# A change to a kernel

A Trainium2 kernel in Tile. Each change is traced through the code before it is run; then its result is given, and at the end why.

## The inputs

From the reference program:

~~~python
D_MODEL = 1024
BATCH = 1
SEQ = 2048
DEPTH = 1
D_MIX = D_MODEL
D_SSM = D_MIX // 2
D_CONV = D_MIX - D_SSM
SSM_GROUP = 16
N_SSM_GROUPS = D_SSM // SSM_GROUP
SSM_STATE = 64
CONV_HEAD_DIM = 64
N_CONV_HEADS = D_CONV // CONV_HEAD_DIM
CONV_WIDTH = 3
D_IN_PROJ = D_SSM + 3 * D_CONV
D_FF = 4 * D_MODEL
RMS_EPS = 1e-6
DT_MIN = 1e-3
DT_MAX = 1e-1
kernel_name = "hymba_s5_shortconv_sandwich_block"
_first_inputs = setup_inputs
_narrow_inputs = setup_inputs
~~~

The reference program's inputs, by name, type and shape:

~~~text
x: float32 [1, 2048, 1024]
g_pre_mix: float32 [1, 1024]
w_in: float32 [1, 1024, 2048]
lam_re: float32 [1, 32, 64]
lam_im: float32 [1, 32, 64]
log_dt: float32 [1, 32]
b_re: float32 [1, 32, 64, 16]
b_im: float32 [1, 32, 64, 16]
c_re: float32 [1, 32, 16, 64]
c_im: float32 [1, 32, 16, 64]
d_skip: float32 [1, 32, 16]
w_glu: float32 [1, 512, 512]
conv_w: float32 [1, 3, 512]
g_ssm_out: float32 [1, 512]
g_conv_out: float32 [1, 512]
w_out: float32 [1, 1024, 1024]
g_post_mix: float32 [1, 1024]
g_pre_mlp: float32 [1, 1024]
w_up: float32 [1, 1024, 4096]
w_down: float32 [1, 4096, 1024]
g_post_mlp: float32 [1, 1024]
~~~

## The kernel

This version passes the check below. Parts that the changes do not touch are left out, as marked.

~~~python
import math
from contextlib import ExitStack
import concourse.bass as bass
import concourse.tile as tile
from concourse import mybir
from concourse._compat import with_exitstack
from concourse.masks import make_identity
F32 = mybir.dt.float32
F32R = mybir.dt.float32r
BF16 = mybir.dt.bfloat16
I32 = mybir.dt.int32
AF = mybir.ActivationFunctionType
ALU = mybir.AluOpType
PSUM = bass.MemoryType.PSUM
DRAM = bass.MemoryType.DRAM
P = 128
LINE = 16
D = 1024
L = 2048
DM = 512
NG = 32
NS = 64
GH = 16
DFF = 4096
EPS = 1e-6
TC = 8
NCH = L // TC
BLK = 512
HALF = 1024
CB = BLK // TC
MAGIC = 1.5 * 2.0**23
# ... lines 32 to 34 left out
EXP_C = [1.0 / math.factorial(k) for k in range(1, 8)]
SIN_C = [(-1.0) ** k / math.factorial(2 * k + 1) for k in range(1, 7)]
COS_C = [(-1.0) ** k / math.factorial(2 * k) for k in range(1, 8)]
# ... lines 38 to 41 left out
TWO_PI_BELOW = 6.283185
GELU_A = 1.0 / 0.044715
GELU_S = 2.0 * math.sqrt(2.0 / math.pi) * 0.044715
# ... lines 45 to 74 left out
):
    nc = tc.nc
    V, A, G, T = nc.vector, nc.scalar, nc.gpsimd, nc.tensor
    def mm3(ps, lhs, rhs, start, stop):
        (lh, ll), (rh, rl) = lhs, rhs
        T.matmul(ps, lh, rh, start=start, stop=False)
        T.matmul(ps, lh, rl, start=False, stop=False)
        T.matmul(ps, ll, rh, start=False, stop=stop)
    ctx.enter_context(tc.manual_schedule(engines={mybir.EngineType.PE, mybir.EngineType.Pool}))
    const = ctx.enter_context(tc.tile_pool(name="const", bufs=1))
    dram = ctx.enter_context(tc.tile_pool(name="dram", bufs=1, space=DRAM))
    ident = const.tile([P, P], F32, name="ident")
    make_identity(nc, ident)
    ones = const.tile([P, P], F32, name="ones")
    G.memset(ones, 1.0)
    nhalf = const.tile([P, 8], F32, name="nhalf")
    G.memset(nhalf, -0.5)
    gpm = const.tile([P, 8], F32, name="gpm")
    nc.scalar.dma_start(out=gpm, in_=g_pre_mix)
    warm = const.tile([P, 1], F32, name="warm")
    A.activation(warm, nhalf[:, 0:1], AF.Square)
    rho = const.tile([P, 16], F32, name="rho")
    ztail = const.tile([P, 4, 2], F32, name="ztail")
    G.memset(ztail, 0.0)
    u_d = [dram.tile([8, P, NCH], F32, name=f"u_d{q}") for q in range(4)]
    y_d = [dram.tile([8, P, NCH], F32, name=f"y_d{q}") for q in range(4)]
    yc_d = [dram.tile([P, L], F32, name=f"yc_d{i}") for i in range(4)]
    x1_d = [dram.tile([P, D], F32, name=f"x1_d{t}") for t in range(16)]
    hn_d = [[dram.tile([P, 4, 512], F32, name=f"hn_d{h}{t}") for t in range(4)] for h in range(2)]
    hs_d = [{j: dram.tile([P, 4, 512], F32, name=f"hs_d{h}{j}") for j in (1, 3, 4, 6, 7)} for h in range(2)]
    hid_d = [{j: [dram.tile([P, 512], F32, name=f"hid_d{h}{j}{q}") for q in range(16)] for j in range(1, 8)}
             for h in range(2)]
    def rstd(dst, src, n, inv, tmp):
        G.tensor_scalar(tmp[:, :n], src, inv, EPS, op0=ALU.mult, op1=ALU.add)
        G.tensor_tensor(dst, tmp[:, :n], nhalf[:, :n], op=ALU.pow)
    pa = ExitStack()
    pl = ExitStack()
    prm = pl.enter_context(tc.tile_pool(name="prm", bufs=1, reuse_waits="tile"))
    ssm = pl.enter_context(tc.tile_pool(name="ssm", bufs=1, reuse_waits="tile"))
    act = pa.enter_context(tc.tile_pool(name="act", bufs=1, side="right", reuse_waits="tile"))
    psA = pa.enter_context(tc.tile_pool(name="psA", bufs=1, space=PSUM))
    def ps_tile(tag, shape=(P, BLK)):
        return psA.tile(list(shape), F32, name=tag, bufs={"mm": 4, "S": 1, "Y": 1, "pr": 2}[tag])
    def wrk():
        return act.tile([P, BLK], F32, name="wrk", bufs=6)
    def raw_tile():
        return act.tile([P, BLK], F32, name="raw", bufs=6)
    xt_v = xt.rearrange("(k p) t -> p k t", p=P)
    xb = {}
    rb = act.tile([P, 4, BLK], F32, name="rb", bufs=1)
    sqa = {}
    def load_x_k(blk, k, sums):
        raw = raw_tile()
        nc.sync.dma_start(out=raw, in_=xt_v[:, k, blk * BLK:(blk + 1) * BLK])
        h = act.tile([P, BLK], F32R, name="xh", bufs=16)
        l = act.tile([P, BLK], F32R, name="xl", bufs=16)
        A.activation(h, raw, AF.Copy, scale=gpm[:, k:k + 1])
        V.scalar_tensor_tensor(l, raw, gpm[:, k:k + 1], h.bitcast(F32), op0=ALU.mult, op1=ALU.subtract)
        xb.setdefault(blk, {})[k] = (h, l)
        if sums:
            sum_x_k(blk, k, raw)
        return raw
    def sum_x_k(blk, k, raw):
        if k == 0:
            sqa[blk] = wrk()
            A.activation(sqa[blk], raw, AF.Square)
        else:
            s = wrk()
            A.activation(s, raw, AF.Square)
            (G if blk == 0 else V).tensor_tensor(sqa[blk], sqa[blk], s, op=ALU.add)
    def split(dst_h, dst_l, raw, eng):
        A.activation(dst_h, raw, AF.Copy)
        eng.tensor_tensor(dst_l, raw, dst_h.bitcast(F32), op=ALU.subtract)
    def load_w(src, eng):
        raw = raw_tile()
        nc.sync.dma_start(out=raw, in_=src)
        h = act.tile([P, DM], F32R, name="wh", bufs=8)
        l = act.tile([P, DM], F32R, name="wl", bufs=8)
        split(h, l, raw, eng)
        return h, l
    def load_cv(ct):
        a, b = (load_w(w_cv[ct][:, j, :], V) for j in range(2))
        return [(w[0][:, P * k:P * k + P], w[1][:, P * k:P * k + P]) for w in (a, b) for k in range(4)]
    def proj(ps, w, blk):
        for k in range(8):
            mm3(ps, w[k], xb[blk][k], k == 0, k == 7)
    pss = {}
    def rho_ss(blk):
        p = ps_tile("pr", (P, 4))
        for t in range(4):
            T.matmul(p[:, t:t + 1], sqa[blk][:, t * P:(t + 1) * P], ones[:, 0:1], start=True, stop=True)
        tmp = act.tile([P, 4], F32, name="rtmp", bufs=3)
        V.tensor_scalar(tmp, p, 1.0 / D, EPS, op0=ALU.mult, op1=ALU.add)
        G.tensor_tensor(rho[:, 4 * blk:4 * blk + 4], tmp, nhalf[:, :4], op=ALU.pow)
        rho_dg(blk)
    dgs = {}
    def rho_dg(blk):
        dgs[blk] = []
        for t in range(4):
            dg = act.tile([P, P], F32, name="dg", bufs=4)
            G.tensor_scalar(dg, ident, rho[:, 4 * blk + t:4 * blk + t + 1], 1.0, op0=ALU.mult, op1=ALU.mult)
            dgs[blk].append(dg)
    def rho_bc(blk):
        p = ps_tile("pr")
        for t in range(4):
            T.matmul(p[:, t * P:(t + 1) * P], ones, dgs[blk][t], start=True, stop=True)
        A.activation(rb[:, blk, :], p, AF.Copy)
    def u_out(q, blk, ps):
        ut = wrk().rearrange("p (s c) -> p s c", s=8)
        V.tensor_tensor(ut, ps.rearrange("p (c s) -> p s c", s=8),
                        rb[:, blk, :].rearrange("p (c s) -> p s c", s=8), op=ALU.mult)
        nc.sync.dma_start(out=u_d[q][:, :, blk * CB:(blk + 1) * CB].rearrange("s p c -> p s c"), in_=ut)
    def big():
        return ssm.tile([P, 2, NCH], F32, name="big", bufs=7)
    NP = 48
    def t16(name):
        return prm.tile([P, NP], F32, name=name, tag="pv", bufs=18)
    def tmp16():
        return prm.tile([P, NP], F32, name="ptmp", bufs=8)
    def vexp(dst, src, scale=1.0):
        xs = tmp16()
        V.tensor_scalar(xs, src, scale, 88.7, op0=ALU.mult, op1=ALU.min)
        V.tensor_scalar(xs, xs, -88.0, None, op0=ALU.max)
        k = tmp16()
        V.tensor_scalar(k, xs, 1.0 / math.log(2.0), MAGIC, op0=ALU.mult, op1=ALU.add)
        V.tensor_scalar(k, k, MAGIC, 127.0, op0=ALU.subtract, op1=ALU.min)
# ... lines 201 to 203 left out
        q = tmp16()
        V.tensor_scalar(q, r, EXP_C[6], None, op0=ALU.mult)
        for i in range(5, -1, -1):
            V.scalar_tensor_tensor(q, q, EXP_C[i], r, op0=ALU.add, op1=ALU.mult)
        ki = prm.tile([P, NP], I32, name="ki", bufs=1)
        V.tensor_scalar(ki, k, 127.0, float(2**23), op0=ALU.add, op1=ALU.mult)
        V.scalar_tensor_tensor(dst, q, 1.0, ki.bitcast(F32), op0=ALU.add, op1=ALU.mult)
    pm = {}
    def ssm_params():
        ld = lambda ap, n: cl(ap, n)
        def cl(ap, name, shape=(P, NP)):
            t = prm.tile(list(shape), F32, name=name)
            nc.sync.dma_start(out=t, in_=ap)
            return t
# ... lines 218 to 231 left out
        V.tensor_tensor(lrdt, lr, dt, op=ALU.mult)
        w = t16("w")
        V.tensor_tensor(w, li, dt, op=ALU.mult)
        mag = t16("mag")
        vexp(mag, lrdt)
        r8 = prm.tile([P, NP], F32, name="r8")
        vexp(r8, lrdt, 8.0)
        wh = t16("whi")
        V.tensor_scalar(wh.bitcast(I32), w.bitcast(I32), -4096, None, op0=ALU.bitwise_and)
        wl = t16("wlo")
        V.tensor_tensor(wl, w, wh, op=ALU.subtract)
        t1 = t16("t1")
        V.tensor_scalar(t1, wh, INV_C1, None, op0=ALU.mult)
        n1 = tmp16()
        V.tensor_scalar(n1, t1, MAGIC, MAGIC, op0=ALU.add, op1=ALU.subtract)
        f1 = t16("f1")
        V.tensor_tensor(f1, t1, n1, op=ALU.subtract)
        e = t16("e")
        V.tensor_scalar(e, w, INV_C3, None, op0=ALU.mult)
        V.scalar_tensor_tensor(e, wl, INV_C2, e, op0=ALU.mult, op1=ALU.add)
        V.scalar_tensor_tensor(e, wh, INV_C2, e, op0=ALU.mult, op1=ALU.add)
        V.scalar_tensor_tensor(e, wl, INV_C1, e, op0=ALU.mult, op1=ALU.add)
        al = t16("al")
        n2 = tmp16()
        V.tensor_tensor(al, f1, e, op=ALU.add)
        V.tensor_scalar(n2, al, MAGIC, MAGIC, op0=ALU.add, op1=ALU.subtract)
        V.tensor_tensor(f1, f1, n2, op=ALU.subtract)
        V.tensor_tensor(al, f1, e, op=ALU.add)
        h = t16("h")
        V.tensor_scalar(h, al, math.pi, None, op0=ALU.mult)
        z = t16("z")
        V.tensor_tensor(z, h, h, op=ALU.mult)
        sp = tmp16()
        V.tensor_scalar(sp, z, SIN_C[5], None, op0=ALU.mult)
        for i in range(4, -1, -1):
            V.scalar_tensor_tensor(sp, sp, SIN_C[i], z, op0=ALU.add, op1=ALU.mult)
        sh = t16("sh")
        V.scalar_tensor_tensor(sh, sp, 1.0, h, op0=ALU.add, op1=ALU.mult)
        cp = tmp16()
        V.tensor_scalar(cp, z, COS_C[6], None, op0=ALU.mult)
        for i in range(5, -1, -1):
            V.scalar_tensor_tensor(cp, cp, COS_C[i], z, op0=ALU.add, op1=ALU.mult)
        sn = t16("sn")
        V.scalar_tensor_tensor(sn, cp, 1.0, sh, op0=ALU.add, op1=ALU.mult)
        V.tensor_scalar(sn, sn, 2.0, None, op0=ALU.mult)
        cs = t16("cs")
        V.tensor_tensor(cs, sh, sh, op=ALU.mult)
        V.tensor_scalar(cs, cs, -2.0, 1.0, op0=ALU.mult, op1=ALU.add)
        pr = prm.tile([P, NP, 9], F32, name="powr")
        pi = prm.tile([P, NP, 9], F32, name="powi")
# ... lines 282 to 285 left out
        for m in (1, 2, 4):
# ... lines 287 to 290 left out
            ta = ssm.tile([P, NP, 4], F32, name="ta", tag="big", bufs=7)
            tb = ssm.tile([P, NP, 4], F32, name="tb", tag="big", bufs=7)
# ... lines 293 to 295 left out
            ta = ssm.tile([P, NP, 4], F32, name="ta", tag="big", bufs=7)
            tb = ssm.tile([P, NP, 4], F32, name="tb", tag="big", bufs=7)
# ... lines 298 to 302 left out
        V.tensor_tensor(den, lr, lr, op=ALU.mult)
        V.tensor_tensor(d2, li, li, op=ALU.mult)
        V.tensor_tensor(den, den, d2, op=ALU.add)
        V.reciprocal(den, den)
        nr = t16("nr")
        V.tensor_scalar(nr, pr[:, :, 1], 1.0, None, op0=ALU.subtract)
        ni = pi[:, :, 1]
        cr_ = t16("coefr")
# ... lines 311 to 313 left out
        V.tensor_tensor(ta_, nr, lr, op=ALU.mult)
        V.tensor_tensor(tb_, ni, li, op=ALU.mult)
        V.tensor_tensor(ta_, ta_, tb_, op=ALU.add)
        V.tensor_tensor(cr_, ta_, den, op=ALU.mult)
        tc_ = tmp16()
        td_ = tmp16()
        V.tensor_tensor(tc_, ni, lr, op=ALU.mult)
        V.tensor_tensor(td_, nr, li, op=ALU.mult)
        V.tensor_tensor(tc_, tc_, td_, op=ALU.subtract)
        V.tensor_tensor(ci_, tc_, den, op=ALU.mult)
        yield
        Bbr = prm.tile([P, 16, GH], F32, name="bbr")
        Bbi = prm.tile([P, 16, GH], F32, name="bbi")
        Bs = prm.tile([P, NG, GH], F32, name="bs")
        crb = cr_[:, :16].unsqueeze(2).to_broadcast([P, 16, GH])
        cib = ci_[:, :16].unsqueeze(2).to_broadcast([P, 16, GH])
        tA = ssm.tile([P, NG, GH], F32, name="tA", tag="big", bufs=7)
        tB = ssm.tile([P, NG, GH], F32, name="tB", tag="big", bufs=7)
        a16, b16 = tA[:, :16], tB[:, :16]
        G.tensor_tensor(a16, Br, crb, op=ALU.mult)
        G.tensor_tensor(b16, Bi, cib, op=ALU.mult)
        G.tensor_tensor(Bbr, a16, b16, op=ALU.subtract)
        G.tensor_tensor(a16, Bi, crb, op=ALU.mult)
        G.tensor_tensor(b16, Br, cib, op=ALU.mult)
        G.tensor_tensor(Bbi, a16, b16, op=ALU.add)
# ... lines 339 to 342 left out
        wr = prm.tile([P, 16, 8], F32, name="pwr")
        wi = prm.tile([P, 16, 8], F32, name="pwi")
# ... lines 345 to 347 left out
        pn = prm.tile([P, NG, 9], F32, name="pown")
# ... lines 349 to 353 left out
        n8 = tmp16()
        V.tensor_scalar(f8, f1, 8.0, None, op0=ALU.mult)
        V.tensor_scalar(n8, f8, MAGIC, MAGIC, op0=ALU.add, op1=ALU.subtract)
        V.tensor_tensor(f8, f8, n8, op=ALU.subtract)
        V.tensor_scalar(q1, f8, MAGIC14, MAGIC14, op0=ALU.add, op1=ALU.subtract)
        V.tensor_tensor(q2, f8, q1, op=ALU.subtract)
        V.scalar_tensor_tensor(q2, e, 8.0, q2, op0=ALU.mult, op1=ALU.add)
        io = prm.tile([P, 32], F32, name="iota")
# ... lines 362 to 366 left out
        ang = ssm.tile([P, 16, 32], F32, name="ang", tag="big", bufs=7)
        ang2 = ssm.tile([P, 16, 32], F32, name="ang2", tag="big", bufs=7)
        ang3 = ssm.tile([P, 16, 32], F32, name="ang3", tag="big", bufs=7)
        V.tensor_tensor(ang, iob, q1[:, :16].unsqueeze(2).to_broadcast([P, 16, 32]), op=ALU.mult)
        V.tensor_tensor(ang2, iob, q2[:, :16].unsqueeze(2).to_broadcast([P, 16, 32]), op=ALU.mult)
        V.tensor_tensor(ang3, ang, ang2, op=ALU.add)
        V.tensor_scalar(ang3, ang3, MAGIC, MAGIC, op0=ALU.add, op1=ALU.subtract)
        V.tensor_tensor(ang, ang, ang3, op=ALU.subtract)
        V.tensor_tensor(ang, ang, ang2, op=ALU.add)
        V.tensor_scalar(ang, ang, 0.5, -0.5, op0=ALU.min, op1=ALU.max)
        rs_ = prm.tile([P, 16, 32], F32, name="rots")
        rc_ = prm.tile([P, 16, 32], F32, name="rotc")
        A.activation(rs_, ang, AF.Sin, scale=TWO_PI_BELOW)
        A.activation(ang2, ang, AF.Abs)
        hpi = prm.tile([P, LINE], F32, name="hpi")[:, :1]
        G.memset(hpi, math.pi / 2)
        A.activation(rc_, ang2, AF.Sin, scale=-TWO_PI_BELOW, bias=hpi)
        toep = []
        for i in range(2):
            t = prm.tile([P, 4, P], F32, name=f"toep{i}")
            G.memset(t, 0.0)
            toep.append(t)
        pm.update(r8=r8, Bbr=Bbr, Bbi=Bbi, Bs=Bs, C1=C1, C2=C2, dsk=dsk, wr=wr, wi=wi, pi=pi,
                  pn=pn, rs=rs_, rc=rc_, toep=toep)
    def cmul(eng, dst_r, dst_i, ar, ai, br, bi, shape, tag):
        def tmp():
            return ssm.tile(list(shape), F32, name=tag, bufs=2)
        a, b = tmp(), tmp()
        eng.tensor_tensor(a, ar, br, op=ALU.mult)
        eng.tensor_tensor(b, ai, bi, op=ALU.mult)
        eng.tensor_tensor(dst_r, a, b, op=ALU.subtract)
        a, b = tmp(), tmp()
        eng.tensor_tensor(a, ar, bi, op=ALU.mult)
        eng.tensor_tensor(b, ai, br, op=ALU.mult)
        eng.tensor_tensor(dst_i, a, b, op=ALU.add)
    Wt, Ft, Ut, Tp, Xs, rot = {}, {}, {}, {}, {}, {}
    Gt = {}
    def prep_v(j):
        sh = [P, 8, GH]
        g = [ssm.tile(sh, F32, name=f"G{i}", bufs=2) for i in range(2)]
# ... lines 407 to 413 left out
        f = ssm.tile(sh, F32, name="F", bufs=4)
        fa = ssm.tile(sh, F32, name="ftmp", bufs=1)
        pw = lambda t, o: t[:, o + 2 * j:o + 2 * j + 2, :].unsqueeze(3).to_broadcast(sh)
        cc = lambda t: t[:, 2 * j:2 * j + 2, :].unsqueeze(2).to_broadcast(sh)
        G.tensor_tensor(fa, pw(pm["pn"], 0), cc(pm["C1"]), op=ALU.mult)
        G.tensor_tensor(f, pw(pm["pi"], 16), cc(pm["C2"]), op=ALU.mult)
        G.tensor_tensor(f, fa, f, op=ALU.subtract)
        Ft[j] = f
    def prep_pe(p):
        pt = ps_tile("pr", (P, 4, P))
        W = ssm.tile([P, 4, P], F32, name="W", bufs=2)
# ... lines 425 to 443 left out
    def load_u(p):
        U = ssm.tile([P, 4, NCH], F32, name="U", bufs=2)
        q, g0 = p // 2, 4 * (p % 2)
        uv = u_d[q].rearrange("s (g h) c -> g s h c", h=GH)
        for g in range(4):
            nc.sync.dma_start(out=U[:, g, :], in_=uv[g0 + g])
        Ut[p] = U
    def rotation(j):
        sh = [P, 16, 16]
        t = [ssm.tile(sh, F32, name=f"rot{i}", bufs=2) for i in range(2)]
        lo = lambda n: pm[n][:, j, 0:16].unsqueeze(1).to_broadcast(sh)
        hi = lambda n: pm[n][:, j, 16:32].unsqueeze(2).to_broadcast(sh)
        cmul(G, t[0], t[1], hi("rc"), hi("rs"), lo("rc"), lo("rs"), sh, "rtmp_")
        rot[j] = t
    def ssm_s(j):
        U, W = Ut[j // 2], Wt[j]
        S = ps_tile("S", (P, 2, NCH))
# ... lines 461 to 466 left out
        V.tensor_tensor(tC, S, cs, op=ALU.mult)
        V.tensor_tensor(tS, S, sn, op=ALU.mult)
# ... lines 469 to 476 left out
        V.tensor_tensor(tC, zs, cs, op=ALU.mult)
        V.tensor_tensor(tS, zs, sn, op=ALU.mult)
        X = big()
# ... lines 480 to 484 left out
    def ssm_y(j):
        U, toep, X = Ut[j // 2], Tp[j // 2], Xs[j]
        Y = ps_tile("Y", (P, 2, NCH))
# ... lines 488 to 492 left out
        s = big()
        A.activation(s, Y, AF.Square)
        V.scalar_tensor_tensor(s, s, GELU_A, Y, op0=ALU.add, op1=ALU.mult)
        A.activation(s, s, AF.Sigmoid, scale=GELU_S)
        V.tensor_tensor(s, Y, s, op=ALU.mult)
# ... lines 498 to 502 left out
    for k in range(8):
        raw = load_x_k(2, k, False)
        wu.append(load_w(w_u[k * P:(k + 1) * P, :], V if k % 2 else G))
        sum_x_k(2, k, raw)
    def u_block(blk, kmajor, tags, hooks=()):
        pss = [ps_tile(t) for t in tags]
        wq = lambda k, q: tuple(w[:, q * P:(q + 1) * P] for w in wu[k])
        if kmajor:
            for k in range(8):
# ... lines 512 to 515 left out
            for q in range(4):
                u_out(q, blk, pss[q])
        else:
            for q in range(4):
                for k in range(8):
                    mm3(pss[q], wq(k, q), xb[blk][k], k == 0, k == 7)
                hooks[q]()
                for z in (range(2) if q == 1 else (q,) if q > 1 else ()):
                    u_out(z, blk, pss[z])
    mm4 = ["mm"] * 4
# ... lines 526 to 533 left out
    def u3(q):
        for k in range(8):
            mm3(ps3[q], tuple(w[:, q * P:(q + 1) * P] for w in wu[k]), xb[3][k], k == 0, k == 7)
# ... lines 537 to 552 left out
    cw = const.tile([P, LINE], F32, name="cw")[:, :12].rearrange("p (a b) -> p a b", b=4)
# ... lines 554 to 556 left out
    rho_ss(0)
    u_block(0, False, mm4, [lambda: None, lambda: rho_bc(0), lambda: None, lambda: rho_ss(1)])
    next(params, None)
    prep_v(0)
    prep_v(1)
    cvw = {}
    chunk = {}
    def load_chunk(n):
        i = n % 4
        for g, t in enumerate((i, 8 + i, 4 + i)):
            cvw[n, g] = load_cv(t)
    u_block(1, True, mm4, [lambda: None] * 2 + [lambda: rho_bc(1)])
    load_chunk(0)
    prep_pe(0)
# ... lines 571 to 578 left out
    def pool(name, key, **kw):
        sb[key] = pb.enter_context(tc.tile_pool(name=name, bufs=1, reuse_waits="tile", **kw))
    def mid(name, key, **kw):
        sb[key] = pm_.enter_context(tc.tile_pool(name=name, bufs=1, reuse_waits="tile", **kw))
    def open_left():
        pool("xl", "XL")
        pool("sbw", "W")
        mid("sbl", "L")
    def open_right():
        pool("xr", "XR", side="right")
        mid("sbr", "R", side="right")
    def c8(dt=F32R):
        return sb["XL"].tile([P, 4, 512], dt, name="c8", bufs=4)
    def b8(dt=F32R):
        return sb["XR"].tile([P, 4, 512], dt, name="b8", bufs=14)
    def w2a(dt=F32R):
        return sb["W"].tile([P, 512], dt, name="w2a", bufs=8)
    def s2k():
        return sb["L"].tile([P, 512], F32, name="s2k", bufs=9)
    def r4(name):
        return sb["R"].tile([P, D], F32, name=name, bufs=2)
    def small(name, n, bufs=2):
        return sb["R"].tile([P, LINE], F32, name=name, bufs=bufs)[:, :n]
    def split2(h, l, src, eng):
        raw = s2k()
        nc.sync.dma_start(out=raw, in_=src)
        split(h, l, raw, eng)
    yr, yhl, mh, mc, sqs = {}, {}, {}, {}, {}
    def yprep(blk):
        if blk == 1:
            a, b = c8(), c8()
            hl = [(a[:, q, :], b[:, q, :]) for q in range(4)]
            rs = [t[:, 512 * j:512 * j + 512] for t in (r4("o"), r4("o")) for j in range(2)]
        else:
            hl = [(w2a(), w2a()) for q in range(4)]
            rs = [s2k() for _ in range(4)]
        for q in range(4):
            r = rs[q].rearrange("p (s c) -> p s c", s=8)
            nc.sync.dma_start(out=r, in_=y_d[q][:, :, blk * CB:(blk + 1) * CB].rearrange("s p c -> p s c"))
            nat = lambda t: t.rearrange("p (c s) -> p s c", s=8)
            h, l = hl[q]
            A.activation(nat(h), r, AF.Copy)
            V.tensor_tensor(nat(l), r, nat(h.bitcast(F32)), op=ALU.subtract)
            yr[blk, q] = r
        yhl[blk] = hl
    events = {}
    for j in range(16):
        g = 1 + round(2.6 * j)
        events.setdefault(g, []).append(("S", j))
        events.setdefault(g + 3, []).insert(0, ("Y", j))
        if j % 2 == 0 and j:
            events.setdefault(max(0, g - 4), []).append(("U", j // 2))
            events.setdefault(g - 2, []).append(("P", j // 2))
    def hook(g):
        for kind, j in events.get(g, ()):
            if kind == "U":
                load_u(j)
            elif kind == "P":
                prep_pe(j)
            elif kind == "S":
                ssm_s(j)
                if j + 2 < 16:
                    rotation(j + 2)
                    if j % 2 == 0 and j + 4 < 16:
                        pass
            else:
                ssm_y(j)
                if j + 4 < 16:
                    prep_v(j + 4)
    g = 0
    for n in range(8):
        hf, i = divmod(n, 4)
        for b in range(2):
            blk = 2 * hf + b
            if g == 45:
                pl.close()
                open_left()
                yprep(0)
                gluh, glul = c8(), c8()
                for k in range(4):
                    split2(gluh[:, k, :], glul[:, k, :], w_glu[k * P:(k + 1) * P, :], V)
            r2 = act.tile([P, BLK], F32, name="r2", bufs=2)
            A.activation(r2, rb[:, blk, :], AF.Square)
            ps = ps_tile("mm")
            proj(ps, cvw[n, 0], blk)
            hp = wrk()
            V.tensor_tensor(hp, ps, r2, op=ALU.mult)
            hook(g)
            ps = ps_tile("mm")
            proj(ps, cvw[n, 1], blk)
            zz = act.tile([P, BLK + 2], F32, name="zz", bufs=2)
            G.tensor_copy(zz[:, 0:2], ztail[:, i, :])
            V.tensor_tensor(zz[:, 2:], ps, hp, op=ALU.mult)
            G.tensor_copy(ztail[:, i, :], zz[:, BLK:BLK + 2])
            c = wrk()
            A.activation(c, zz[:, 2:], AF.Copy, scale=cw[:, 2, i:i + 1])
            V.scalar_tensor_tensor(c, zz[:, 1:BLK + 1], cw[:, 1, i:i + 1], c, op0=ALU.mult, op1=ALU.add)
            V.scalar_tensor_tensor(c, zz[:, 0:BLK], cw[:, 0, i:i + 1], c, op0=ALU.mult, op1=ALU.add)
            hook(g + 1)
            ps = ps_tile("mm")
            proj(ps, cvw[n, 2], blk)
            yt = wrk()
            V.tensor_tensor(yt, ps, c, op=ALU.mult)
            nc.sync.dma_start(out=yc_d[i][:, blk * BLK:(blk + 1) * BLK], in_=yt)
            hook(g + 2)
            g += 3
            if b == 0 and n + 1 < 8:
                load_chunk(n + 1)
            if n == 3:
                for k in range(8):
                    load_x_k(2 + b, k, False)
    pa.close()
    open_right()
    psB = pb.enter_context(tc.tile_pool(name="psB", bufs=1, space=PSUM))
    def pst(tag, shape=(P, BLK)):
        return psB.tile(list(shape), F32, name=tag, bufs={"A": 4, "B": 3, "C": 1}[tag])
    gcv = small("gcv", 4, 1)
    nc.sync.dma_start(out=gcv, in_=g_conv)
    def sumsq(blk, br, i, src):
        t = s2k()
        if br:
            A.activation(t, src, AF.Square)
        else:
            G.tensor_tensor(t, src, src, op=ALU.mult)
        if i == 0:
            sqs[blk, br] = t
        else:
            (V if br else G).tensor_tensor(sqs[blk, br], sqs[blk, br], t, op=ALU.add)
    def cprep(blk):
        h, l = (c8(), c8()) if blk % 2 else (b8(), b8())
        mc[blk] = (h, l)
        for i in range(4):
            yc = s2k()
            nc.sync.dma_start(out=yc, in_=yc_d[i][:, blk * BLK:(blk + 1) * BLK])
            A.activation(h[:, i, :], yc, AF.Copy, scale=gcv[:, i:i + 1])
            V.scalar_tensor_tensor(l[:, i, :], yc, gcv[:, i:i + 1], h[:, i, :].bitcast(F32),
                                   op0=ALU.mult, op1=ALU.subtract)
            sumsq(blk, 1, i, yc)
    def glu(blk):
        h, l = b8(), b8()
        mh[blk] = (h, l)
        for m in range(4):
            ps = pst("B")
            for k in range(4):
                mm3(ps, (gluh[:, k, m * P:(m + 1) * P], glul[:, k, m * P:(m + 1) * P]),
                    yhl[blk][k], k == 0, k == 3)
            sg = s2k()
            A.activation(sg, ps, AF.Sigmoid)
            V.tensor_tensor(sg.rearrange("p (c s) -> p c s", s=8),
                            yr[blk, m].rearrange("p s c -> p c s"),
                            sg.rearrange("p (c s) -> p c s", s=8), op=ALU.mult)
            A.activation(h[:, m, :], sg, AF.Copy, scale=gss[:, m:m + 1])
            V.scalar_tensor_tensor(l[:, m, :], sg, gss[:, m:m + 1], h[:, m, :].bitcast(F32),
                                   op0=ALU.mult, op1=ALU.subtract)
            sumsq(blk, 0, m, sg)
            for _ in range(2):
                next(wo_steps, None)
    wo = {}
    def load_wo():
        for h in (1, 0):
            for k in range(4 * h, 4 * h + 4):
                wo[k] = b8()
            for dh in range(2):
                for k in range(4 * h, 4 * h + 4):
                    t = wo[k]
                    split2(t[:, 2 * dh, :], t[:, 2 * dh + 1, :],
                           w_out[k * P:(k + 1) * P, dh * 512:dh * 512 + 512], V if h else G)
                    yield
    rrs = {}
    def norms(blk, br):
        pq = pst("C", (P, 4))
        for t in range(4):
            T.matmul(pq[:, t:t + 1], sqs[blk, br][:, t * P:(t + 1) * P], ones[:, 0:1], start=True, stop=True)
        rr = small(f"rr{br}", 4)
        sr = small("sr", 4)
        rh = rho[:, 4 * blk:4 * blk + 4]
        if br:
            V.tensor_tensor(sr, pq, rh, op=ALU.mult)
            V.tensor_tensor(sr, sr, rh, op=ALU.mult)
            V.tensor_scalar(sr, sr, 1.0 / DM, EPS, op0=ALU.mult, op1=ALU.add)
        else:
            V.tensor_scalar(sr, pq, 1.0 / DM, EPS, op0=ALU.mult, op1=ALU.add)
        G.tensor_tensor(rr, sr, nhalf[:, :4], op=ALU.pow)
        if br:
            V.tensor_tensor(rr, rr, rh, op=ALU.mult)
        rrs[blk, br] = rr
    def junk():
        return sb["R"].tile([P, D], BF16, name="junk", bufs=1)
    def wout(blk, aside=()):
        aside = iter(aside)
        for t in range(4):
            tt = 4 * blk + t
            xx = r4("xx")
            nc.sync.dma_start(out=xx, in_=x[tt * P:(tt + 1) * P, :])
            o = r4("o")
            for br, m in ((1, mc[blk]), (0, mh[blk])):
                for dh in range(2):
                    sl = slice(dh * 512, dh * 512 + 512)
                    ps = pst("A")
                    for k in range(4):
                        w = wo[4 * br + k]
                        mm3(ps, tuple(z[:, k, t * P:(t + 1) * P] for z in m),
                            (w[:, 2 * dh, :], w[:, 2 * dh + 1, :]), k == 0, k == 3)
                    if t == 0 and dh == 0:
                        norms(blk, br)
                    rr = rrs[blk, br]
                    if br:
                        A.activation(o[:, sl], ps, AF.Copy, scale=rr[:, t:t + 1])
                    else:
                        V.scalar_tensor_tensor(o[:, sl], ps, rr[:, t:t + 1], o[:, sl],
                                               op0=ALU.mult, op1=ALU.add)
                    next(aside, None)
            s1 = small("s1", 4)
            A.activation(junk(), o, AF.Square, accum_out=s1[:, 0:1])
            V.tensor_tensor(o, o, gpo, op=ALU.mult)
            rstd(s1[:, 1:2], s1[:, 0:1], 1, 1.0 / D, s1[:, 2:3])
            V.scalar_tensor_tensor(xx, o, s1[:, 1:2], xx, op0=ALU.mult, op1=ALU.add)
            nc.sync.dma_start(out=x1_d[tt], in_=xx)
            s3 = small("s3", 4)
            A.activation(junk(), xx, AF.Square, accum_out=s3[:, 0:1])
            V.tensor_tensor(o, xx, gmb, op=ALU.mult)
            rstd(s3[:, 1:2], s3[:, 0:1], 1, 1.0 / D, s3[:, 2:3])
            V.tensor_scalar(o, o, s3[:, 1:2], None, op0=ALU.mult)
            dst = hn_d[blk // 2][t].rearrange("p (k b) c -> p k b c", b=2)[:, :, blk % 2, :]
            nc.sync.dma_start(out=dst, in_=o.rearrange("p (k c) -> p k c", k=2))
    ORDER = (1, 4, 5, 7, 3, 2, 6)
    LEFT = {1: ((0, 0), 1, (1, 1)), 2: ((1, 0), 1, (1, 1)), 3: ((0, 0),), 4: ((1, 1),), 5: ((0, 0), 1, (0, 1)),
            6: ((1, 0), -1, (0, 0)), 7: ((0, 1), -1, (1, 1))}
    RIGHT = {1: ((0, 0), 1, (1, 1)), 2: ((0, 0),), 3: ((0, 1), -1, (1, 1)), 4: ((1, 0), -1, (0, 0)), 5: ((1, 1),),
             6: ((0, 0), 1, (0, 1)), 7: ((1, 0), 1, (1, 1))}
    pm_op = {1: ALU.add, -1: ALU.subtract}
    def hsum(hf, t, get):
        u, v = get(), get()
        nc.sync.dma_start(out=u, in_=hn_d[hf][t])
        for i, j in enumerate((1, 3, 4, 6, 7)):
            (k0, b0), sign, (k1, b1) = RIGHT[j]
            dst = v[:, i, :] if i < 4 else u[:, 2 * k0 + b0, :]
            V.tensor_tensor(dst, u[:, 2 * k0 + b0, :], u[:, 2 * k1 + b1, :], op=pm_op[sign])
            nc.sync.dma_start(out=hs_d[hf][j][:, t, :], in_=dst)
    X, rows = {}, {}
    def xload(hf, j):
        rows[hf, j] = r = b8(F32)
        if j in hs_d[hf]:
            nc.sync.dma_start(out=r, in_=hs_d[hf][j])
        else:
            ((k, b),) = RIGHT[j]
            for t in range(4):
                nc.sync.dma_start(out=r[:, t, :], in_=hn_d[hf][t][:, 2 * k + b, :])
    def xbuild(hf, j):
        r = rows.pop((hf, j))
        get = c8 if j in ORDER[:4:2] else b8
        h, l = get(), get()
        X[hf, j] = h, l
        for k in range(4):
            pt = pst("B" if k % 4 else "C")
            for t in range(4):
                T.transpose(pt[:, t * P:(t + 1) * P], r[:, t, k * P:(k + 1) * P], ident)
            A.activation(h[:, k, :], pt, AF.Copy)
            V.tensor_tensor(l[:, k, :], pt, h[:, k, :].bitcast(F32), op=ALU.subtract)
            yield
    gss = sb["R"].tile([P, LINE], F32, name="gss", bufs=1)[:, :4]
    nc.sync.dma_start(out=gss, in_=g_ssm)
    yprep(1)
    cprep(0)
    gpo = sb["R"].tile([P, D], F32, name="gp", bufs=1)
    nc.sync.dma_start(out=gpo, in_=g_post_mix.partition_broadcast(P))
    gmb = sb["R"].tile([P, D], F32, name="gm", bufs=1)
    nc.sync.dma_start(out=gmb, in_=g_pre_mlp.partition_broadcast(P))
    wo_steps = load_wo()
    glu(0)
    glu(1)
    for _ in wo_steps:
        pass
    yprep(2)
    NF = DFF // 256
    wraw, W = {}, {}
    def wload(n):
        f = n % NF
        wraw[n] = r = b8(F32)
        for i in range(2):
            nc.sync.dma_start(out=r[:, 2 * i:2 * i + 2, :], in_=w_up[2 * f + i])
    def wprep(n, j, eng=G, tmp=None):
        r = wraw[n]
        q = [r[:, 2 * i + k, :] for i, k in LEFT[j][::2]]
        src = q[0]
        if len(q) > 1:
            src = (tmp or t2)()
            eng.tensor_tensor(src, q[0], q[1], op=pm_op[LEFT[j][1]])
        h, l = (w2a(), w2a()) if j in ORDER[:4] else (w2b(), w2b())
        split(h, l, src, V)
        W[n, j] = h, l
    def first():
        wload(0)
        xload(0, ORDER[0])
        for j in ORDER[:2]:
            for _ in xbuild(0, j):
                yield
            xload(0, ORDER[ORDER.index(j) + 1])
            for i in ORDER[2 * (j == ORDER[1]):][:2]:
                wprep(0, i, V, s2k)
                yield
    wout(0, (cprep(1) for _ in range(1)))
    glu(2)
    yprep(3)
    wout(1, (cprep(2) for _ in range(1)))
    glu(3)
    wout(2, (hsum(0, i // 4 - 1, lambda: c8(F32)) if i % 4 == 3 and i > 3 else None for i in range(16)))
    hsum(0, 3, lambda: c8(F32))
    cprep(3)
    wout(3, first())
    pm_.close()
    mid("sbu", "U")
    def w2b(dt=F32R):
        return sb["U"].tile([P, 512], dt, name="w2b", bufs=8)
    def t2(shape=(P, 512), dt=F32):
        return sb["U"].tile(list(shape), dt, name="t2", bufs=14)
    def square(c):
        A.activation(c, c, AF.Relu)
        A.activation(c, c, AF.Square)
    def product(hf, n, j, st):
        ps = pst("A")
        (wh, wl), (xh, xl) = W.pop((n, j)), X[hf, j]
        for k in range(4):
            sl = slice(k * P, k * P + P)
            mm3(ps, (wh[:, sl], wl[:, sl]), (xh[:, k, :], xl[:, k, :]), k == 0, k == 3)
        if j in (1, 4, 5):
            st["e", j] = e = t2()
        if j == 1:
            A.activation(e, ps, AF.Copy)
        elif j == 4:
            st[0, 0] = c = t2()
            V.tensor_tensor(c, ps, st["e", 1], op=ALU.add)
            A.activation(e, ps, AF.Copy)
        elif j == 5:
            c = st[0, 0]
            V.tensor_tensor(c, c, ps, op=ALU.subtract)
# ... lines 915 to 924 left out
        elif j == 2:
# ... lines 926 to 928 left out
            square(c)
        else:
            c = st[1, 1]
            V.tensor_tensor(c, ps, c, op=ALU.add)
            square(c)
    def hidden(hf, f, st):
        for j in ORDER:
            q = [st[i, b] for b, i in LEFT[j][::2]]
            src = q[0]
            if len(q) > 1:
                src = t2()
                V.tensor_tensor(src, q[0], q[1], op=pm_op[LEFT[j][1]])
            nc.sync.dma_start(out=hid_d[hf][j][f], in_=src)
    wd = w_down.rearrange("(f i p) d -> f i p d", i=2, p=P)
    DORDER = (1, 3, 4, 5, 7, 2, 6)
    todo = [(j, s) for j in DORDER for s in range(8)]
    opnd = {}
    def dload(j, s):
        sides = []
        for side in range(3):
            if side < 2:
                raws = [[(w2b if side else w2a)(F32)] for _ in range(2)]
                for q in range(2):
                    nc.sync.dma_start(out=raws[q][0], in_=hid_d[side][j][2 * s + q])
            else:
                raws = [[t2() for _ in RIGHT[j][::2]] for _ in range(2)]
                for q in range(2):
                    for r, (i, dh) in zip(raws[q], RIGHT[j][::2]):
                        nc.sync.dma_start(out=r, in_=wd[2 * s + q][i][:, dh * 512:dh * 512 + 512])
            sides.append(raws)
        out_ = []
        for side, raws in enumerate(sides):
            t = b8() if side else c8()
            for q, r in enumerate(raws):
                if len(r) > 1:
                    G.tensor_tensor(r[0], r[0], r[1], op=pm_op[RIGHT[j][1]])
                split(t[:, q, :], t[:, 2 + q, :], r[0], V)
            out_.append(t)
        opnd[j, s] = out_
    xload(0, ORDER[3])
    for j in ORDER[4:]:
        wprep(0, j, V)
    builds = [(0, j) for j in ORDER[2:]]
    for hf in range(2):
        for f in range(NF):
            n = hf * NF + f
            last = hf == 0 and f == NF - 1
            if n + 1 < 2 * NF:
                wload(n + 1)
            if last:
                builds = [(1, j) for j in ORDER]
                xload(*builds[0])
                xload(*builds[1])
            st = {}
            for at, j in enumerate(ORDER):
                product(hf, n, j, st)
                if builds and (at or not last):
                    for _ in xbuild(*builds.pop(0)):
                        pass
                    if len(builds) > 1:
                        xload(*builds[1])
                if n + 1 < 2 * NF:
                    wprep(n + 1, j)
                elif at in (4, 5):
                    dload(*todo[at - 4])
            hidden(hf, f, st)
            if n in (2, 4, 6, 8):
                hsum(1, n // 2 - 1, lambda: b8(F32))
    gpl = [t2() for _ in range(2)]
    for c in range(2):
        nc.sync.dma_start(out=gpl[c], in_=g_post_mlp[c * 512:c * 512 + 512].partition_broadcast(P))
    acc8 = [b8(F32) for _ in range(8)]
    def acc(hf, b, t):
        a = acc8[4 * hf + 2 * b + t // 2].rearrange("p a c -> p (a c)")
        return a[:, D * (t % 2):D * (t % 2) + D]
    def add_out(j, hf, t, ps):
        q = lambda b, dh: acc(hf, b, t)[:, dh * 512:dh * 512 + 512]
        put = lambda b, dh: A.activation(q(b, dh), ps, AF.Copy)
        add = lambda b, dh: V.tensor_tensor(q(b, dh), ps, q(b, dh), op=ALU.add)
        sub = lambda b, dh: V.tensor_tensor(q(b, dh), q(b, dh), ps, op=ALU.subtract)
        if j == 1:
            put(0, 0)
            V.tensor_copy(q(1, 1), ps)
        elif j == 3:
            put(0, 1)
            add(1, 1)
        elif j == 4:
            add(0, 0)
            put(1, 0)
        elif j == 5:
            sub(0, 0)
            add(0, 1)
        elif j == 7:
            add(0, 0)
        elif j == 2:
            add(1, 0)
            sub(1, 1)
        else:
            add(1, 1)
    def junk2():
        return t2((P, D), BF16)
    def f4():
        return sb["U"].tile([P, 8], F32, name="f4", bufs=20)
    def x1row(tt):
        xx = [t2() for _ in range(2)]
        for c in range(2):
            nc.sync.dma_start(out=xx[c], in_=x1_d[tt][:, c * 512:c * 512 + 512])
        return xx
    COL = [slice(0, 512), slice(512, 1024)]
    def whole(hf, t):
        tt, a = 8 * hf + t, acc(hf, 0, t)
        xx, s1 = x1row(tt), f4()
        A.activation(junk2(), a, AF.Square, accum_out=s1[:, 0:1])
        rstd(s1[:, 1:2], s1[:, 0:1], 1, 1.0 / D, s1[:, 2:3])
        for c, sl in enumerate(COL):
            V.scalar_tensor_tensor(a[:, sl], a[:, sl], s1[:, 1:2], gpl[c], op0=ALU.mult, op1=ALU.mult)
            V.tensor_tensor(xx[c], xx[c], a[:, sl], op=ALU.add)
            nc.sync.dma_start(out=out[tt * P:(tt + 1) * P, sl], in_=xx[c])
    fin = {}
    def first_half(hf, t):
        a, s1 = acc(hf, 1, t), f4()
        fin[hf, t] = s1
        A.activation(junk2()[:, :512], a[:, :512], AF.Square, accum_out=s1[:, 0:1])
        V.tensor_scalar(s1[:, 0:1], s1[:, 0:1], 1.0 / D, EPS, op0=ALU.mult, op1=ALU.add)
        V.tensor_tensor(a[:, :512], a[:, :512], gpl[0], op=ALU.mult)
    def last_half(hf, t):
        tt, a, s1 = 8 * hf + 4 + t, acc(hf, 1, t), fin[hf, t]
        xx = x1row(tt)
        A.activation(junk2()[:, :512], a[:, 512:], AF.Square, accum_out=s1[:, 1:2])
        V.tensor_tensor(a[:, 512:], a[:, 512:], gpl[1], op=ALU.mult)
        V.tensor_scalar(s1[:, 2:3], s1[:, 1:2], 1.0 / D, s1[:, 0:1], op0=ALU.mult, op1=ALU.add)
        G.tensor_tensor(s1[:, 3:4], s1[:, 2:3], nhalf[:, :1], op=ALU.pow)
        for c, sl in enumerate(COL):
            V.scalar_tensor_tensor(xx[c], a[:, sl], s1[:, 3:4], xx[c], op0=ALU.mult, op1=ALU.add)
            nc.sync.dma_start(out=out[tt * P:(tt + 1) * P, sl], in_=xx[c])
    BANKS = ["A"] * 4 + ["B"] * 3 + ["C"]
    later = []
    for at, (j, s) in enumerate(todo):
        if at + 2 < len(todo):
            dload(*todo[at + 2])
        if s == 0:
            ps = [pst(tag) for tag in BANKS]
        def mms(hf, t, s_, q):
            a, b = opnd[j, s_][hf], opnd[j, s_][2]
            sl = slice(t * P, t * P + P)
            mm3(ps[4 * hf + t], (a[:, q, sl], a[:, 2 + q, sl]), (b[:, q, :], b[:, 2 + q, :]),
                s_ == 0 and q == 0, s_ == 7 and q == 1)
        final = j == DORDER[-1]
        if final and s == 6:
            continue
        if final and s == 7:
            for hf in range(2):
                for t in range(4):
# ... lines 1082 to 1085 left out
                    last_half(hf, t)
            continue
        for hf in range(2):
            for q in range(2):
                for t in range(4):
                    mms(hf, t, s, q)
                    if s == 7 and q == 1:
                        add_out(j, hf, t, ps[4 * hf + t])
                        if j == 7:
                            later.append((whole, hf, t))
                        elif j == 2:
                            later.append((first_half, hf, t))
            if later and s != 7:
                fn, *args = later.pop(0)
                fn(*args)
    pm_.close()
    pb.close()
_ORDER = ["x", "xt", "w_u", "w_cv", "w_glu", "w_out", "w_up", "w_down", "lam_re", "lam_im", "log_dt", "b_re", "b_im",
          "b_ri", "b_ir", "c_ri", "c_ir", "d_skip", "g_pre_mix", "g_ssm", "g_conv", "conv_w", "g_post_mix", "g_pre_mlp",
          "g_post_mlp"]
def _layout(inputs):
    import numpy as np
    v = {k: np.asarray(a)[0] for k, a in inputs.items()}
    ap = lambda a: a.reshape(16, 2, NS, *a.shape[2:]).transpose(1, 2, 0, *range(3, a.ndim + 1)).reshape(P, 16, *a.shape[2:])
    two = lambda a, b: np.concatenate([a, b], 0)
    par = lambda a: np.concatenate([ap(a), two(a.T, a.T)], 1)
    col = lambda a, n: a.reshape(n, P).T
    coltile = lambda w: w.reshape(8, P, -1, P).transpose(2, 1, 0, 3)
    o = {
        "x": v["x"],
# ... lines 1116 to 1123 left out
        "lam_im": par(v["lam_im"]),
        "log_dt": par(np.broadcast_to(v["log_dt"][:, None], (NG, NS))),
        "b_re": ap(v["b_re"]),
        "b_im": ap(v["b_im"]),
# ... lines 1128 to 1141 left out
def kernel(**inputs):
    import concourse.bacc as _bacc
    from concourse.bass_utils import run_bass_kernel_spmd as _run
    nc = _bacc.Bacc("TRN2", target_bir_lowering=False, num_devices=1)
    laid = _layout(inputs)
    arrays, args = {}, []
    for name in _ORDER:
        a = laid[name]
        arrays[f"in_{name}_dram"] = a
        args.append(nc.dram_tensor(f"in_{name}_dram", a.shape, mybir.dt.from_np(a.dtype), kind="ExternalInput").ap())
    args.append(nc.dram_tensor("out_dram", (L, D), F32, kind="ExternalOutput").ap())
# ... lines 1153 to 1157 left out
~~~

## The check

Each version is built for the chip and then run in the instruction-level simulator with its race detector on. The run must end, and the outputs must be finite and agree with the reference within bounds. A version can fail by a data race, a semaphore race, a deadlock, NaN or inf, wrong values, a read of memory that it has not written, or a refusal by the build. The simulator fills memory that was never written with NaN and refuses most reads of bytes that still belong to an earlier tile. Tile gives a tile its slot at its first write; tiles of one tag take their slots in the order in which the code first writes them, while other ready work may be reordered; a deadlock over slots is found when the kernel is built.

## Change 1, to the kernel above

~~~diff
--- before.py
+++ after.py
@@ -1,5 +1,6 @@
 import math
 from contextlib import ExitStack
+from itertools import chain
 import concourse.bass as bass
 import concourse.tile as tile
 from concourse import mybir
@@ -603,6 +604,9 @@
         raw = s2k()
         nc.sync.dma_start(out=raw, in_=src)
         split(h, l, raw, eng)
+    def run(*gens):
+        for _ in chain(*gens):
+            pass
     yr, yhl, mh, mc, sqs = {}, {}, {}, {}, {}
     def yprep(blk):
         if blk == 1:
@@ -613,14 +617,16 @@
             hl = [(w2a(), w2a()) for q in range(4)]
             rs = [s2k() for _ in range(4)]
         for q in range(4):
-            r = rs[q].rearrange("p (s c) -> p s c", s=8)
+            yr[blk, q] = r = rs[q].rearrange("p (s c) -> p s c", s=8)
             nc.sync.dma_start(out=r, in_=y_d[q][:, :, blk * CB:(blk + 1) * CB].rearrange("s p c -> p s c"))
+        yhl[blk] = hl
+        yield
+        for q in range(4):
             nat = lambda t: t.rearrange("p (c s) -> p s c", s=8)
-            h, l = hl[q]
+            (h, l), r = hl[q], yr[blk, q]
             A.activation(nat(h), r, AF.Copy)
             V.tensor_tensor(nat(l), r, nat(h.bitcast(F32)), op=ALU.subtract)
-            yr[blk, q] = r
-        yhl[blk] = hl
+            yield
     events = {}
     for j in range(16):
         g = 1 + round(2.6 * j)
@@ -653,7 +659,7 @@
             if g == 45:
                 pl.close()
                 open_left()
-                yprep(0)
+                run(yprep(0))
                 gluh, glul = c8(), c8()
                 for k in range(4):
                     split2(gluh[:, k, :], glul[:, k, :], w_glu[k * P:(k + 1) * P, :], V)
@@ -707,13 +713,21 @@
     def cprep(blk):
         h, l = (c8(), c8()) if blk % 2 else (b8(), b8())
         mc[blk] = (h, l)
-        for i in range(4):
-            yc = s2k()
-            nc.sync.dma_start(out=yc, in_=yc_d[i][:, blk * BLK:(blk + 1) * BLK])
+        raw = {}
+        for i in range(-2, 4):
+            if i < 2:
+                raw[i + 2] = s2k()
+                nc.sync.dma_start(out=raw[i + 2], in_=yc_d[i + 2][:, blk * BLK:(blk + 1) * BLK])
+                if i < 0:
+                    continue
+            if i == 0:
+                yield
+            yc = raw[i]
             A.activation(h[:, i, :], yc, AF.Copy, scale=gcv[:, i:i + 1])
             V.scalar_tensor_tensor(l[:, i, :], yc, gcv[:, i:i + 1], h[:, i, :].bitcast(F32),
                                    op0=ALU.mult, op1=ALU.subtract)
             sumsq(blk, 1, i, yc)
+            yield
     def glu(blk):
         h, l = b8(), b8()
         mh[blk] = (h, l)
@@ -788,6 +802,8 @@
                         V.scalar_tensor_tensor(o[:, sl], ps, rr[:, t:t + 1], o[:, sl],
                                                op0=ALU.mult, op1=ALU.add)
                     next(aside, None)
+            if t == 3:
+                run(aside)
             s1 = small("s1", 4)
             A.activation(junk(), o, AF.Square, accum_out=s1[:, 0:1])
             V.tensor_tensor(o, o, gpo, op=ALU.mult)
@@ -810,6 +826,7 @@
     def hsum(hf, t, get):
         u, v = get(), get()
         nc.sync.dma_start(out=u, in_=hn_d[hf][t])
+        yield
         for i, j in enumerate((1, 3, 4, 6, 7)):
             (k0, b0), sign, (k1, b1) = RIGHT[j]
             dst = v[:, i, :] if i < 4 else u[:, 2 * k0 + b0, :]
@@ -838,8 +855,7 @@
             yield
     gss = sb["R"].tile([P, LINE], F32, name="gss", bufs=1)[:, :4]
     nc.sync.dma_start(out=gss, in_=g_ssm)
-    yprep(1)
-    cprep(0)
+    run(yprep(1), cprep(0))
     gpo = sb["R"].tile([P, D], F32, name="gp", bufs=1)
     nc.sync.dma_start(out=gpo, in_=g_post_mix.partition_broadcast(P))
     gmb = sb["R"].tile([P, D], F32, name="gm", bufs=1)
@@ -847,9 +863,7 @@
     wo_steps = load_wo()
     glu(0)
     glu(1)
-    for _ in wo_steps:
-        pass
-    yprep(2)
+    run(wo_steps)
     NF = DFF // 256
     wraw, W = {}, {}
     def wload(n):
@@ -869,22 +883,20 @@
         W[n, j] = h, l
     def first():
         wload(0)
-        xload(0, ORDER[0])
         for j in ORDER[:2]:
-            for _ in xbuild(0, j):
+            xload(0, j)
+        yield
+        for i, j in enumerate(ORDER[:2]):
+            for n in ORDER[2 * i:2 * i + 2]:
                 yield
-            xload(0, ORDER[ORDER.index(j) + 1])
-            for i in ORDER[2 * (j == ORDER[1]):][:2]:
-                wprep(0, i, V, s2k)
-                yield
-    wout(0, (cprep(1) for _ in range(1)))
+                wprep(0, n, V, s2k)
+            yield from xbuild(0, j)
+        xload(0, ORDER[2])
+    wout(0, chain(yprep(2), cprep(1)))
     glu(2)
-    yprep(3)
-    wout(1, (cprep(2) for _ in range(1)))
+    wout(1, chain(yprep(3), cprep(2)))
     glu(3)
-    wout(2, (hsum(0, i // 4 - 1, lambda: c8(F32)) if i % 4 == 3 and i > 3 else None for i in range(16)))
-    hsum(0, 3, lambda: c8(F32))
-    cprep(3)
+    wout(2, chain(cprep(3), *(hsum(0, t, lambda: c8(F32)) for t in range(4))))
     wout(3, first())
     pm_.close()
     mid("sbu", "U")
@@ -993,7 +1005,7 @@
                     dload(*todo[at - 4])
             hidden(hf, f, st)
             if n in (2, 4, 6, 8):
-                hsum(1, n // 2 - 1, lambda: b8(F32))
+                run(hsum(1, n // 2 - 1, lambda: b8(F32)))
     gpl = [t2() for _ in range(2)]
     for c in range(2):
         nc.sync.dma_start(out=gpl[c], in_=g_post_mlp[c * 512:c * 512 + 512].partition_broadcast(P))
~~~

### Trace

1. Hunks in order.
 - Import of `chain`, and a new helper `run(*gens)` that drains generators.
 - `yprep` becomes a generator: loads first, one yield, then four splits with a yield each. Tags `s2k`, `w2a`, `c8`, `o`.
 - The call at `g == 45` becomes `run(yprep(0))`.
 - `cprep` becomes a generator with loads two ahead. Tags `s2k`, `c8`/`b8`.
 - `wout` drains `aside` at `t == 3`.
 - `hsum` yields once after its load. Tag `c8` or `b8`.
 - Calls: `run(yprep(1), cprep(0))`, then `run(wo_steps)`; `yprep(2)` moves from before `wout(0)` to inside it.
 - `first` loads two row tiles ahead, and its preps precede its builds. Tags `b8`, `w2a`, `s2k`, and in `xbuild` also `c8` and the PSUM tags `B` and `C`.
 - `wout(0..2)` get new chains; `cprep(3)` now precedes `hsum(0, *)`.
 - The late `hsum(1, ...)` is wrapped in `run`.

2. Is any generator created but never drained? `yprep(0)`, `yprep(1)`, `cprep(0)` and `hsum(1, ...)` go through `run`. The others go to `wout`, which does 16 `next(aside, None)` calls, then `run(aside)` at `t == 3`. In `wout(0)`, `yprep(2)` gives 5 yields and `cprep(1)` gives 5, so the 11th call ends the chain. In `wout(2)`: 5 + 4 = 9 yields, ended by the 10th call. In `wout(3)`: `first` yields 1 + 2·(2+4) = 13, ended by the 14th. All bodies run. `chain(*gens)` over one generator, as in `run(wo_steps)`, is legal, and later `next(wo_steps, None)` calls return None.

3. `cprep` by hand. i = -2: `raw[0]` loaded, `continue`. i = -1: `raw[1]`. i = 0: `raw[2]` loaded, yield, then `yc = raw[0]` processed. i = 1: `raw[3]` loaded, `raw[1]` processed. i = 2 and 3: no load, `raw[2]` and `raw[3]` processed. Each raw is written by its own `dma_start` before the first read, with index `yc_d[i + 2]` matching `raw[i + 2]`. `sumsq(blk, 1, i, yc)` still sees i = 0 first, so `sqs[blk, 1]` is set before the additions.

4. `yprep` by hand. `yr[blk, q]` is assigned in the first loop and read in the second as `(h, l), r = hl[q], yr[blk, q]`. Values and shapes are as before. `yhl[2]` is set by the first `next` in `wout(0)`, and `glu(2)` comes after that `wout` has drained its chain. `yprep(3)` drains in `wout(1)`, ahead of `glu(3)`. Likewise `mc[1]` is filled in `wout(0)`, `mc[2]` in `wout(1)`, `mc[3]` in `wout(2)`, each one call before its reader.

5. `s2k`, 9 slots. Can looking ahead exhaust them?
 - `cprep(0)`: `yr[0, *]` holds 4. First writes follow: raw0, raw1, raw2, t0 (held as `sqs`), raw3, which makes 9. t1 needs raw0 back. raw0's accessors are the Copy, the subtract and the Square, none of which needs another `s2k` slot once t0 exists. t2 then takes raw1's or t1's slot. It advances.
 - `wout(0)`: `sqs[0,1]`, `sqs[0,0]`, `sqs[1,0]` are held at entry, and `yprep(2)` adds 4, making 7. `norms(0, 1)` is called before the first `next` and `norms(0, 0)` before the third, so both `sqs[0, *]` release through PE matmuls that do not depend on the chain. `cprep(1)` starts on the 6th `next`: held `sqs[1,0]` + 4, then raw0–2 and t0 make 9, and raw3 takes raw0's slot.
 - `glu(2)` starts with 6 held; sg and t of the first trip make 8, and `yr[2, m]` releases with each m.
 - `wout(1)` repeats the pattern with `yr[3, *]`.
 - `wout(2)` holds three `sqs` and runs `cprep(3)` with no `yr`. `wout(3)` holds two or three plus the temporaries of `wprep`.
 No cycle appears.

6. `w2a`, 8 slots. `yprep(0)` takes 8, freed by the matmuls of `glu(0)`. `yprep(2)` takes 8, freed in `glu(2)`. `yprep(3)` takes 8, freed in `glu(3)`. `first` then preps j = 1, 4 and 5, 7, two tiles each: 8. Every release comes from PE work earlier in PE's fixed order than any consumer.

7. `c8`, 4 slots, where the order of first writes changed. gluh, glul, then `yprep(1)`'s pair fill the four. `mc[1]` takes the pair freed by `glu(1)`. `mc[3]` is now the next pair: available once `wout(1)` has read `mc[1]` or `glu(3)` has read gluh and glul. Suppose `mc[3]` takes one pair; it then stays held until the end of `wout(3)`. Is anything left for `hsum`? The other pair is free after `glu(3)`/`wout(1)`, both earlier on PE than `wout(2)`. u0, v0 take it and release once the `hs_d` stores end; then u1, v1 and so on to t = 3. `xbuild(0, 1)` in `wout(3)` takes that pair for h and l. `xbuild(0, 5)`, after `wout(3)`, takes `mc[3]`'s slots. The order closes without a wait on later work.

8. `b8`, 14 slots. `mc[0]` 2, `mh[0]` 2, wo 8, `mh[1]` 2: 14. `mh[2]` and `mc[2]` reuse the four freed by `wout(0)`. `mh[3]` reuses `mh[1]`'s after `wout(1)`. During `wout(3)`: wo 8 + `mh[3]` 2 = 10, leaving four. `first` now takes three at once: `wload(0)`, `xload(0, 1)`, `xload(0, 4)`. Then `xbuild(0, 4)` needs two more for h and l, since 4 is not in `ORDER[:4:2]` = (1, 5). h gets the fourth slot; l needs the slot of row tile 1.
 Does that close on itself? Row tile 1's last readers are the `T.transpose` calls of `xbuild(0, 1)`, which come before those of `xbuild(0, 4)` on PE, and their results go to `c8`. So it releases first. Then `xload(0, ORDER[2])`, the sixth tile, takes row tile 4's slot after its last transposes, which precede it in the code. Peak is 14.

9. PSUM in `wout(3)`: each `pt` uses "C" for k = 0 and "B" otherwise, shared with `norms` on "C". `norms(3, br)` finishes its reads with V instructions that depend on no transpose. The tiles rotate in PE order, so a transpose waits only on earlier evacuations.

10. DRAM order. `hsum(0, t)` reads `hn_d[0][t]`, stored by `wout(0)` and `wout(1)`, both earlier in code than `wout(2)`. `xload(0, 1)` and `xload(0, 4)` read `hs_d[0]`, stored by all four `hsum(0, *)` in `wout(2)`. The Trainium skill says two DMAs on one engine are not ordered by the queue, so the completion semaphore must carry this. The tiles in `dram` come from a pool, so their accesses are tracked and the waits generated from program order, which is unchanged in direction.

11. `first` order: `wprep(0, n, V, s2k)` reads `wraw[0]`, set by `wload(0)` at the start. `t2` is not yet defined there, but `(tmp or t2)` stops at `s2k`. `W[0, j]` exists for j = 1, 4, 5, 7 as before, and `rows[0, 5]` is left for `builds[0]`. `for n in ORDER[...]` shadows nothing that is used later.

12. Pool's fixed order: the moved asides issue nothing on Pool (`cprep` adds with V, `hsum` with V, `wprep` with V), so Pool gains no new instruction ahead of `rstd` or `norms`. Operands and engines are the old ones. Lines left out (`product`, `ssm_y` and others) lie outside the changed calls.

13. Weighing: no misplaced read or missing drain was found, and arithmetic order is the same. The riskiest new access is the second early row tile in `first`, at a full `b8` tag; it is closed by row tile 1's transposes preceding those of `xbuild(0, 4)`. The remaining risk is a slot deadlock from the scheduler's ordering of the tight `s2k` and `b8` tags. The forecast is a pass.

Verdict before the run: it passes the check (chance of passing: 86 in 100).

### Result

The version deadlocked.

~~~text
DeadlockException: Deadlock detected!
Tile s2k_5160 (needed by I-5161, InstActivation from kernel.py::706) is waiting for a slot of tag 's2k' (without tag= or offset=, a tile's tag is its name) of pool 'sbl' (bufs=9); all of that tag's slots are held by s2k_4864, s2k_5002, s2k_5003, s2k_5004, s2k_5005, s2k_5120, s2k_5122, s2k_5140, s2k_5156.
Tile B_5403 (needed by I-5404, InstMatmult from kernel.py::81) is waiting for a slot of tag 'B' (without tag= or offset=, a tile's tag is its name) of pool 'psB' (bufs=3); all of that tag's slots are held by B_5341, B_5361, B_5382.
Tile xx_5638 (needed by I-5639, InstDMACopy from kernel.py::786) is waiting for a slot of tag 'xx' (without tag= or offset=, a tile's tag is its name) of pool 'sbr' (bufs=2); all of that tag's slots are held by xx_5424, xx_5542.
If the tiles on a line above must be live at the same time, raise bufs= for their tag or give some of them another tag.
  line 1165, in kernel: with tile.TileContext(nc) as tc:
~~~

## Trying a fix

`s2k_5160`, first written by I-5161, is t1, the Square of raw1 in `cprep(1)` inside `wout(0)`. Counting tiles and instructions gives the nine holders: `s2k_4864` is `sqs[1, 0]`, 5002 to 5005 are `yr[2, *]`, 5120 and 5122 are raw1 and raw2, 5140 is t0 kept as `sqs[1, 1]`, 5156 is raw3. raw3, loaded by the change's `if i < 2` block before `yc = raw[1]`, took the slot raw0 left. raw1 releases only after t1's own Square; `yr` needs `glu(2)`, and both sums need `wout(1)`, so PE's B and the `xx` lines are followers. `cprep(2)` beside `yr[3, *]` repeats the count. A repair must give raw0's slot to t1: load `raw[i + 2]` after `sumsq` of i, which cures every `cprep` call without a tenth slot.

~~~diff
--- before.py
+++ after.py
@@ -715,12 +715,11 @@
         mc[blk] = (h, l)
         raw = {}
-        for i in range(-2, 4):
-            if i < 2:
-                raw[i + 2] = s2k()
-                nc.sync.dma_start(out=raw[i + 2], in_=yc_d[i + 2][:, blk * BLK:(blk + 1) * BLK])
-                if i < 0:
-                    continue
-            if i == 0:
-                yield
+        def load(i):
+            raw[i] = s2k()
+            nc.sync.dma_start(out=raw[i], in_=yc_d[i][:, blk * BLK:(blk + 1) * BLK])
+        load(0)
+        load(1)
+        yield
+        for i in range(4):
             yc = raw[i]
             A.activation(h[:, i, :], yc, AF.Copy, scale=gcv[:, i:i + 1])
@@ -728,4 +727,6 @@
                                    op0=ALU.mult, op1=ALU.subtract)
             sumsq(blk, 1, i, yc)
+            if i < 2:
+                load(i + 2)
             yield
     def glu(blk):
~~~

With five slots held, raw0, raw1, t0 and raw2 make nine. t1 then takes raw0's slot, raw3 and t2 take those of raw1 and t1, and t3 takes raw2's; each is released by work already able to run. The five yields and all values stay, and two loads still precede the first use. The margin is zero at nine. A second fault hidden behind this one, in the `c8` or `b8` order of `wout(2)` and `wout(3)`, is the remaining risk. Chance of passing: 88 in 100.

The patched version passed the check.

The run confirms that the kernel builds and passes when `cprep` loads `raw[i + 2]` after the `sumsq` of trip i; the patched version was not run on a chip. Giving raw0's slot to t1 is one repair and not, as the try's "must" has it, the only one: by the same count a tenth slot would also let t1 in, if the pool has room for it (not run). The patch cures the fault for the check and keeps the look-ahead, giving up only part: `raw[2]` and `raw[3]` are issued one trip's arithmetic later. The shared generator mends `cprep(2)` too, whose failure was counted but not run alone.

## Why change 1 failed

Deciding rule, from the message and the code: when all slots of its tag are held, a tile waits at its first write until a holder is released, and tiles of one tag are first written in code order. A tile computed from a loaded tile therefore must not come after loads that take the last slots, unless some holder can be released without that tile's write.

Before the change, `cprep` loaded one raw tile per trip, directly before its square. With `sqs[1, 0]` and the four `yr` tiles held, raw, running sum and square made 8, or 9 while `sqs[0, 0]` still waited for `norms(0, 0)`.

On a chip. The build stops while the instructions are being ordered, so no program exists and nothing reaches a chip.

The trace in hindsight. Step 5 went wrong. For `wout(0)` it counted to "raw3 takes raw0's slot" and stopped one tile early: the second square t1 was never placed. For `cprep(0)` the same step did follow t1, correctly: with no `sqs` held beforehand, 4 + 3 raws + t0 + t1 = 9. It was assumed that the case with one more held tile would also advance.

Carrying i = 1 through `sumsq` would have shown that raw0's slot is already spent when t1 asks for one.

"`wout(1)` repeats the pattern" is true but not reassuring: with `sqs[2,0]` and `yr[3, *]` the same count reaches ten (not run). "No cycle appears" is false, and step 13 ranked `b8` as riskiest, naming `s2k` only under the remaining risk. The patched version's pass bears out that the `c8` and `b8` orders close.

To carry over. When a change adds load-ahead to tiles sharing a tag with the temporaries computed from them, count slots at each first write, past the first trip and until the pattern repeats or the loop ends, including tiles held for later calls. Where a tile has to wait, check whether any holder can be released without it; its own source cannot.
